# A change to a kernel

A Trainium2 kernel in raw Bass. Each change is traced through the code before it is run; then its result is given, and at the end why.

## The inputs

From the reference program:

~~~python
D_MODEL = 1024
BATCH = 1
SEQ = 128
DEPTH = 1
DEC_BATCH = 1
DEC_SEQ = 2048
PAST_LEN = 128
GRID_W = 64
D_HYENA = 512
D_RET = 512
N_RET_HEADS = 4
RET_HEAD_DIM = D_RET // N_RET_HEADS
RET_CHUNK = 128
SHORT_CONV = 3
FILTER_EMB = 33
FILTER_HIDDEN = 64
N_EXPERTS = 16
EC_CAPACITY_FACTOR = 2
D_EXPERT = 1024
ROPE_BASE = 10000.0
EPS = 1e-6
IN_COLS = 3 * D_HYENA + 4 * D_RET + 2 * D_MODEL
kernel_name = "hybrid_hyena_retention_ec_dit_step"
F32 = jnp.float32
~~~

The reference program's inputs, by name, type and shape:

~~~text
x_prompt: float32 [1, 128, 1024]
x_sample: float32 [1, 2048, 1024]
state_ret_fwd: float32 [1, 1, 4, 128, 128]
state_ret_bwd: float32 [1, 1, 4, 128, 128]
c: float32 [1, 1024]
c_ctx: float32 [1024]
w_mod: float32 [1, 1024, 6144]
b_mod: float32 [1, 6144]
norm1_g: float32 [1, 1024]
w_in: float32 [1, 1024, 5632]
hy_conv_w: float32 [1, 3, 1536]
hy_conv_b: float32 [1, 1536]
hy_f_w1: float32 [1, 33, 64]
hy_f_b1: float32 [1, 64]
hy_f_freq: float32 [1, 64]
hy_f_w2: float32 [1, 64, 64]
hy_f_b2: float32 [1, 64]
hy_f_w3: float32 [1, 64, 1024]
hy_decay: float32 [1, 1024]
hy_bias: float32 [1, 512]
ret_decay_fwd: float32 [1, 4]
ret_decay_bwd: float32 [1, 4]
ret_gn_g: float32 [1, 512]
w_hy_o: float32 [1, 512, 1024]
w_ret_o: float32 [1, 512, 1024]
w_out: float32 [1, 1024, 1024]
norm2_g: float32 [1, 1024]
w_router: float32 [1, 1024, 16]
w_e_gate: float32 [1, 16, 1024, 1024]
w_e_up: float32 [1, 16, 1024, 1024]
w_e_down: float32 [1, 16, 1024, 1024]
norm_f_g: float32 [1024]
~~~

## The kernel

This version passes the check below. Parts that the changes do not touch are left out, as marked.

~~~python
import numpy as np
import concourse.bass as bass
from concourse import mybir
from contextlib import ExitStack
F32 = mybir.dt.float32
I32 = mybir.dt.int32
BF16 = mybir.dt.bfloat16
F32R = mybir.dt.float32r
ALU = mybir.AluOpType
ACT = mybir.ActivationFunctionType
AX = mybir.AxisListType
P = 128
DM = 1024
KT = DM // P
LAT, CTX = 2048, 128
NLAT = LAT // P
NT = NLAT + 1
TOK = LAT + CTX
# ... lines 19 to 21 left out
NE, CAP, CCAP = 16, 2 * LAT // 16, 2 * CTX // 16
# ... lines 23 to 29 left out
        self.sem = sem
        self.steps, self.k, self.next = list(steps), len(steps), 0
# ... lines 32 to 34 left out
    def at(self, rnd, step):
        return (rnd + 2) * self.k + self.steps.index(step) + 1
    def inc(self, step):
        assert self.steps[self.next % self.k] == step, (self.steps[self.next % self.k], step)
        self.next += 1
        return self.sem, 1
# ... lines 41 to 50 left out
def product(pe, out, lhs, rhs, start, stop):
    pe.matmul(out, lhs[0], rhs[0], start=start, stop=False)
    pe.matmul(out, lhs[0], rhs[1], start=False, stop=False)
    return pe.matmul(out, lhs[1], rhs[0], start=False, stop=stop)
def makers(nc, ctx, s, phase):
    sb = lambda n, sh, dt=F32: ctx.enter_context(nc.sbuf_tensor(f"{phase}_{n}", sh, dt))
    pb = lambda n, sh: ctx.enter_context(nc.psum_tensor(f"{phase}_{n}", sh, F32))
    def sem(n):
        s["own"].append(s["stack"].enter_context(nc.semaphore(f"{phase}_{n}")))
        return s["own"][-1]
# ... lines 61 to 64 left out
        for sem in each if isinstance(each, list) else [each]:
            sp.sem_inc(sem, HAD)
def retire(sp, s):
    for sem in s["last"]:
        sp.sem_clear(sem)
def take(v, k):
    return bass.ds(v, k)
# ... lines 72 to 80 left out
    ahead, behind = (32 * j + n2).ravel().astype(f8), (LAT - 32 * j - n2).ravel().astype(f8)
# ... lines 82 to 96 left out
    up = np.zeros((P, 2, P))
# ... lines 98 to 120 left out
    cc = np.concatenate([np.cos(ph), np.sin(ph)], 1)
# ... lines 122 to 126 left out
    pos = np.arange(LAT)
# ... lines 128 to 149 left out
        sb, pb, sem, counted = makers(nc, ctx, s, "filters")
# ... lines 151 to 274 left out
                    pe.wait_ge(ast.sem, ast.at(t, "hid"))
# ... lines 276 to 290 left out
                    pe.wait_ge(ast.sem, ast.at(N2 + h, "hid"))
# ... lines 292 to 418 left out
def layout(x):
# ... lines 420 to 439 left out
    o["state_f"] = c(x["state_ret_fwd"][0, 0].transpose(1, 0, 2).reshape(P, 512))
    o["state_b"] = c(x["state_ret_bwd"][0, 0].transpose(1, 0, 2).reshape(P, 512))
    o["w_hy_o"] = c(x["w_hy_o"][0].reshape(CB, P, DM).transpose(1, 0, 2))
    o["w_ret_o"] = c(x["w_ret_o"][0].reshape(CB, P, DM).transpose(1, 0, 2))
    o["w_out"] = c(x["w_out"][0].reshape(KT, P, DM).transpose(1, 0, 2))
# ... lines 445 to 453 stand in the diff
    return {
        "own": [], "last": [], "stack": ExitStack(), "last_stack": ExitStack(),
        "ident": sb("ident", [P, P]),
# ... lines 457 to 484 left out
def phase_tokens(nc, d, s):
    with ExitStack() as ctx:
        sb, pb, sem, counted = makers(nc, ctx, s, "tokens")
        wh = sb("w_high", [P, 4, KT, 512], F32R)
        wl = sb("w_low", [P, 4, KT, 512], F32R)
# ... lines 490 to 495 left out
        hh = sb("h_high", [P, 2, KT, P], F32R)
        hl = sb("h_low", [P, 2, KT, P], F32R)
# ... lines 498 to 509 left out
        raw = sb("raw", [P, 8])
# ... lines 511 to 518 left out
        ldw, ldc = [sem(f"ld_w{n}") for n in range(3)], sem("ld_c")
# ... lines 520 to 524 left out
        rld = [sem(f"ld_rope{h}") for h in range(2)]
# ... lines 526 to 625 left out
                    pe.wait_ge(AF.sem, AF.at(t, "high"))
                    pe.wait_ge(VF.sem, VF.at(t, "low"))
# ... lines 628 to 673 left out
                    act.wait_ge(PF.sem, PF.at(t - 1, "xT"))
# ... lines 675 to 681 left out
                    act.wait_ge(PF.sem, PF.at(t, "xT"))
                    act.wait_ge(hst, 16 * t + HAD)
                    act.wait_ge(VF.sem, VF.at(t - 1, "low"))
# ... lines 685 to 730 left out
                    v.wait_ge(PF.sem, PF.at(t, "xT"))
                    v.wait_ge(hst, 16 * t + HAD)
                    v.wait_ge(AF.sem, AF.at(t - 1, "high"))
# ... lines 734 to 736 left out
                    v.wait_ge(AF.sem, AF.at(t, "high"))
# ... lines 738 to 761 left out
                    v.wait_ge(VB.sem, VB.at(t, name + "s2"))
# ... lines 763 to 824 left out
        sb, pb, sem, counted = makers(nc, ctx, s, "hyin")
        hh = sb("hT_high", [P, KT, TOK], F32R)
        hl = sb("hT_low", [P, KT, TOK], F32R)
        raw = sb("w_hy", [P, KT, P])
        wh = sb("w_high", [P, 2, KT, P], F32R)
        wl = sb("w_low", [P, 2, KT, P], F32R)
# ... lines 831 to 852 left out
        AW, VW = (counted(f"{n}_w_hy", [f"w{m}" for m in range(3)]) for n in ("act", "dve"))
        ldc = sem("ld_hyc")
# ... lines 855 to 947 left out
                def split(i, m):
                    slot = (3 * i + m) % 2
                    act.wait_ge(wld, i * 48 + 16 * (m + 1))
                    act.wait_ge(PS.sem, PS.at(i, "z04") if m == 2 else PS.at(i - 1, zs[m + 1][4]))
                    act.activation(wh[:, slot].rearrange("p a b -> p (a b)"), raw[:].rearrange("p a b -> p (a b)"),
                                   ACT.Copy).then_inc(*AW.inc(f"w{m}"))
# ... lines 954 to 992 left out
                def split(i, m):
                    slot = (3 * i + m) % 2
                    v.wait_ge(AW.sem, AW.at(i, f"w{m}"))
                    flat = lambda a: a.rearrange("p a b -> p (a b)")
                    v.tensor_tensor(flat(wl[:, slot]), flat(raw[:]), flat(wh[:, slot]).bitcast(F32), ALU.subtract)\
                     .then_inc(*VW.inc(f"w{m}"))
# ... lines 999 to 1044 left out
        sb, pb, sem, counted = makers(nc, ctx, s, "spectrum")
# ... lines 1046 to 1054 left out
        pu = pb("pu", [P, 4, 512])
# ... lines 1056 to 1078 left out
                def load(t, m):
                    sp.dma_start(ks[:, m], pairs("kspec")[take(t, 1)]).then_inc(ld[m], 16)
                    sp.dma_start(us[:, m], pairs("uspec")[take(t, 1)]).then_inc(ld[m], 16)
                    sp.dma_start(tg[:, m], d["tg"][take(t, 1)]).then_inc(ld[m], 16)
# ... lines 1083 to 1112 left out
                def back(t, m):
                    pe.wait_ge(VS.sem, VS.at(t, "p"))
                    pe.wait_ge(AB.sem, AB.at(t - 2, "q"))
                    pe.matmul(pq[:, m % 2, :], tg[:, m, 320:448], a[:, m % 2, :], start=True, stop=True)\
                      .then_inc(*PB.inc("q"))
# ... lines 1118 to 1127 left out
                def back(t, m, k=None):
                    act.wait_ge(PB.sem, PB.at(t, "q"))
                    act.activation(q[:, m % 2, :], pq[:, m % 2, :], ACT.Copy).then_inc(*AB.inc("q"))
# ... lines 1131 to 1160 left out
        sb, pb, sem, counted = makers(nc, ctx, s, "hyout")
# ... lines 1162 to 1170 left out
        pr = sb("pr", [P, 4, 512])
        yc = sb("yc", [P, CB, P])
        py = pb("py", [P, 4, 512])
        pc = pb("pc", [P, 3, 512])
        ldc, stc = sem("ld_c4"), sem("st_c4")
# ... lines 1176 to 1188 left out
                def load(i, h):
                    sp.dma_start(q[:, h], d["qspec"][:, :, take(i * P, P)]).then_inc(ld[h], 16)
                    sp.dma_start(x2[:, h, :], d["x2"][take(i, 1), :, 0:LAT]).then_inc(ld[h], 16)
# ... lines 1192 to 1256 left out
        sb, pb, sem, counted = makers(nc, ctx, s, "retention")
# ... lines 1258 to 1268 left out
        raw = sb("raw5", [P, 8])
# ... lines 1270 to 1283 left out
        ldc = sem("ld_c5")
# ... lines 1285 to 1319 left out
                        sp.wait_ge(GB.sem, GB.at(r - SL, "sum"))
# ... lines 1321 to 1356 left out
                        pe.wait_ge(GB.sem, GB.at(r - 1, "sum"))
# ... lines 1358 to 1365 left out
                def turn(r, h):
                    pe.wait_ge(VB.sem, VB.at(r, "y"))
                    pe.wait_ge(AY.sem, AY.at(r - 2, "yT"))
                    for e in range(HEADS):
                        cut = slice(P * e, P * e + P)
                        mm = pe.transpose(pY[:, h, cut], y[:, h, cut], s["ident"][:])
                    mm.then_inc(*PY.inc("yT"))
# ... lines 1373 to 1402 left out
                def body(r, m, k):
                    h = m % 2
                    act.wait_ge(VB.sem, VB.at(r, "mv3"))
                    act.activation(rstd[:, h, :], mv[:, h, :, 1], ACT.Sqrt, bias=eps[:]).then_inc(*AB.inc("std"))
# ... lines 1407 to 1437 left out
                v.tensor_tensor(mask[:], mask[:], s["ident"][:].unsqueeze(1).broadcast_to([P, HEADS, P]), ALU.add)\
# ... lines 1439 to 1490 left out
                    g.wait_ge(GB.sem, GB.at(r - 1, "sum"))
# ... lines 1492 to 1507 left out
def phase_merge(nc, d, s):
    HC = KT // 2
    ROUNDS = 2 * len(SPANS)
    with ExitStack() as ctx:
        sb, pb, sem, counted = makers(nc, ctx, s, "merge")
        raw = sb("w_gates", [P, KT, 2, P])
        wh = sb("w_gates_high", [P, HC, KT, 2, P], F32R)
        wl = sb("w_gates_low", [P, HC, KT, 2, P], F32R)
        wy = sb("w_y", [P, HC, 2, CB, P])
        hT = sb("hT6", [P, KT, 512])
        hh = sb("hT_high", [P, KT, 512], F32R)
        hl = sb("hT_low", [P, KT, 512], F32R)
        y = sb("y6", [P, 2, 2, CB, 512])
        yc = sb("y_context", [P, 2, CB, CTX])
        gate = sb("gate", [P, 2, 2, 512])
        part = sb("part", [P, 2, 512])
        m = sb("m6", [P, 2, 512])
        pg = pb("pg", [P, 2, 2, 512])
        py = pb("py6", [P, 2, 2, 512])
        gld = sem("ld_gates")
# ... lines 1528 to 1534 left out
        AH = counted("act_split", [f"h{q}" for q in range(KT)])
# ... lines 1536 to 1696 left out
def phase_out(nc, d, s):
    LOOP = NLAT - 2
    with ExitStack() as ctx:
        sb, pb, sem, counted = makers(nc, ctx, s, "out")
        wh = sb("w_out_high", [P, KT, DM], F32R)
        wl = sb("w_out_low", [P, KT, DM], F32R)
        w = sb("w_out", [P, KT, DM])
        wr = sb("w_router", [P, KT, NE])
        gate = sb("gate1", [P, 2, DM])
# ... lines 1706 to 1723 left out
        pr = pb("pr", [P, NE])
# ... lines 1725 to 1739 left out
        with nc.Block() as block:
            @block.sync
            def _(sp):
                had(sp, xst, rst)
                def load(t, h, at):
                    sp.wait_ge(VF.sem, VF.at(t - 2, "low"))
                    sp.dma_start(mT[:, h], d["merged"][:, :, take(at, P)]).then_inc(mld[h], 16)
# ... lines 1747 to 1750 left out
                def stores(t, h, k, more):
                    at, ahead = (t * P, (t + 2) * P) if isinstance(t, int) else (sp.snap(t * P), sp.snap((t + 2) * P))
# ... lines 1753 to 1788 left out
            def _(pe):
# ... lines 1790 to 1793 left out
                    pe.wait_ge(AF.sem, AF.at(t, "high"))
                    pe.wait_ge(VF.sem, VF.at(t, "low"))
# ... lines 1796 to 1804 left out
                def turn(t, h):
                    pe.wait_ge(VB.sem, VB.at(t, "h2"))
                    pe.wait_ge(AB.sem, AB.at(t - 1, "hT"))
                    pe.wait_ge(VB.sem, VB.at(t - 1, "hT"))
                    for q in range(KT):
                        mm = pe.transpose(tp[:, P * q:P * q + P], row[:, h, P * q:P * q + P], s["ident"][:])
                    mm.then_inc(*PB.inc("hT"))
# ... lines 1812 to 1834 left out
            def _(act):
# ... lines 1836 to 1844 left out
                def back(t, h, k, more):
# ... lines 1846 to 1875 left out
            def _(v):
# ... lines 1877 to 1879 left out
                    v.wait_ge(AF.sem, AF.at(t, "high"))
# ... lines 1881 to 1894 left out
                def back(t, h, k, n, more):
# ... lines 1896 to 1929 left out
                for t in range(LOOP + 1, NT + 1):
                    if t < NT:
                        back(t, t % 2, t // 2, int(t == NLAT), t + 2 < NT)
# ... lines 1933 to 1949 stand in the diff
        cand = sb("cand", [P, 2], I32)
        bit = sb("bit", [P, 2], I32)
        cnt = sb("cnt", [P, 2])
        met = sb("met", [P, 2], I32)
        need = sb("need", [P, 2])
        pos = sb("pos", [P, 3, P])
        ends = sb("ends", [P, 2])
        below = sb("below", [P, NLAT, CAP], BF16)
        below_c = sb("below_c", [P, CCAP], BF16)
        ones = sb("ones", [P, 1], BF16)
        ids = sb("ids", [P, 2, 3], I32)
# ... lines 1961 to 1984 stand in the diff
        CG, CP = counted("pool_gather", ["carry"]), counted("pool_add", ["before", "added"])
        spare = sb("spare9", [P, 4])
        R0 = counted("dve_arrange", ["zero", "a0", "a1", "ac", "prob", "thr", "bit"])
        RB = counted("dve_bits", ["cand", "cl", "cc", "met", "bit", "thr"])
        R1 = counted("dve_slots", ["gl", "gc", "need", "tl", "tc", "s0", "s1", "e0", "e1", "lim", "k0", "k1",
# ... lines 1990 to 2010 stand in the diff
                for h in range(2):
# ... lines 2012 to 2017 stand in the diff
                for dst, src in ((seg, d["seg"]), (caps[:], d["caps"]), (slot[:], d["slot"])):
# ... lines 2019 to 2062 stand in the diff
                    pe.wait_ge(RB.sem, RB.at(i, "cc"))
                    pe.matmul(pi[:, 0:2], seg[:, 0:P], cnt[:], start=True, stop=True).then_inc(*QB.inc("sum"))
                for name, ready, half, src in (("above", "gc", 0, cnt), ("ahead", "e1", 1, ends), ("slots", "f1", 1, ends)):
                    pe.wait_ge(R1.sem, R1.at(0, ready))
                    pe.matmul(pi[:, 0:2], seg[:, P * half:P * half + P], src[:], start=True, stop=True)\
# ... lines 2068 to 2074 stand in the diff
                    pe.wait_ge(VM.sem, VM.at(e, "mc"))
                    pe.wait_ge(VI.sem, VI.at(e - 1, "i2"))
                    for half in range(2):
                        for n in range(NLAT):
# ... lines 2079 to 2143 stand in the diff
                AG.give(act)
# ... lines 2145 to 2181 stand in the diff
                for b in range(2):
# ... lines 2183 to 2189 stand in the diff
                v.wait_ge(ldc, 80)
                parts = lambda a, n: a[:, 0:2, :] if n == 0 else a[:, 2, :]
                with v.Fori(0, BITS, 1) as i:
                    v.wait_ge(RB.sem, RB.at(i - 1, "thr"))
                    v.tensor_tensor(cand[:], thr[:], bit[:], ALU.bitwise_or).then_inc(*RB.inc("cand"))
                    v.wait_ge(RB.sem, RB.at(i, "cand"))
                    for n, name in enumerate(("cl", "cc")):
                        v.tensor_scalar(parts(over, n), parts(prob, n), cand[:, n:n + 1].bitcast(F32), 0.0, ALU.is_ge,
                                        ALU.add, accum_out=cnt[:, n:n + 1]).then_inc(*RB.inc(name))
                    v.wait_ge(QB.sem, QB.at(i, "sum"))
# ... lines 2200 to 2223 left out
                v.wait_ge(Q1.sem, Q1.at(0, "ahead"))
# ... lines 2225 to 2230 left out
                v.tensor_tensor(tie[:], tie[:], over[:], ALU.add).then_inc(*R1.inc("sel"))
                done("sel")
                running(tie, "p", "f")
                v.wait_ge(Q1.sem, Q1.at(0, "slots"))
                v.tensor_copy(need[:], pi[:, 0:2]).then_inc(*R1.inc("off"))
                done("off")
                for n in range(2):
# ... lines 2238 to 2244 stand in the diff
                    g, b = n // 2, n % 2
                    v.tensor_scalar(below[:, n, :], slot[:], pos[:, b, take(e * 8 + g, 1)], None, ALU.is_ge)\
                     .then_inc(*VM.inc(f"m{n}"))
                def passed_context(e):
                    v.tensor_scalar(below_c[:], slot[:, 0:CCAP], pos[:, 2, take(e * 8, 1)], None, ALU.is_ge)\
                     .then_inc(*VM.inc("mc"))
                def numbers(e, h, k):
                    v.wait_ge(PI.sem, PI.at(e, "ids"))
                    if not (isinstance(k, int) and k == 0):
                        v.wait_ge(ga, e * 48 - 48)
# ... lines 2255 to 2315 stand in the diff
                g.memset(spare[:], 0.0).then_inc(pc, 1)
                g.wait_ge(pc, 1)
                CG.give(g)
                CP.give(g)
                def carry(steps, name, column):
                    g.tensor_tensor(spare[:, column:column + 1], spare[:, 0:1], spare[:, 0:1], ALU.add)\
                     .then_inc(*steps.inc(name))
# ... lines 2323 to 2329 stand in the diff
                        g.indirect_dma_start(xs[0:m, n, :], None, d["h2"],
                                             bass.IndirectOffsetOnAxis(ap=ids[0:m, h, n:n + 1], axis=0)).then_inc(ga, 16)
                gather(0, 0)
# ... lines 2333 to 2339 stand in the diff
                        g.indirect_dma_start(d["xacc"], bass.IndirectOffsetOnAxis(ap=sids[0:m, h, n:n + 1], axis=0),
                                             ye[0:m, n, :], None, compute_op=ALU.add).then_inc(sc[h], 16)
                    g.wait_ge(sc[h], 48 * (k + 1))
                    carry(CP, "added", 3)
                experts(g, body)
                for h in range(2):
                    g.wait_ge(sc[h], 48 * NE // 2)
def phase_final(nc, d, s):
    SL = 4
    with ExitStack() as ctx:
        sb, pb, sem, counted = makers(nc, ctx, s, "final")
# ... lines 2351 to 2356 left out
        ldc, cv = sem("ld_cf"), sem("consts_f")
# ... lines 2358 to 2366 left out
        with nc.Block() as block:
            @block.sync
            def _(sp):
                had(sp, st)
                def load(t, m):
                    sp.dma_start(x[:, m], d["xacc"][take(t * P, P), :]).then_inc(ld[m], 16)
# ... lines 2373 to 2393 left out
            def _(act):
                AS.give(act)
                act.wait_ge(cv, 1)
                def body(t, m, k):
                    act.wait_ge(ld[m], 16 * (k + 1))
                    act.wait_ge(VS.sem, VS.at(t - SL // 2, "y") if False else VS.at(t - 2, "y"))
                    act.activation(junk[:], x[:, m], ACT.Square, scale=DM ** -0.5, accum_out=rstd[:, m:m + 1])\
                       .then_inc(*AS.inc("sq"))
                    act.wait_ge(AS.sem, AS.at(t, "sq"))
                    act.activation(rstd[:, m:m + 1], rstd[:, m:m + 1], ACT.Sqrt, bias=eps[:]).then_inc(*AS.inc("std"))
                in_loop(act, body)
            @block.vector
            def _(v):
# ... lines 2407 to 2409 left out
                def body(t, m, k):
                    v.wait_ge(AS.sem, AS.at(t, "std"))
                    v.reciprocal(rstd[:, m:m + 1], rstd[:, m:m + 1]).then_inc(*VS.inc("rstd"))
                    v.wait_ge(st[m], 16 * k + HAD)
                    v.wait_ge(VS.sem, VS.at(t, "rstd"))
                    v.scalar_tensor_tensor(y[:, m], x[:, m], rstd[:, m:m + 1], gf[:], ALU.mult, ALU.mult)\
                     .then_inc(*VS.inc("y"))
# ... lines 2417 to 2450 left out
~~~

## The check

Each version is built for the chip and then run in the instruction-level simulator with its race detector on. The run must end, and the outputs must be finite and agree with the reference within bounds. A version can fail by a data race, a semaphore race, a deadlock, NaN or inf, wrong values, a read of memory that it has not written, or a refusal by the build. The simulator fills memory that was never written with NaN and refuses most reads of bytes that still belong to an earlier tile. The race detector takes semaphore waits and drains, with what follows from them, as order. Queue order serves between TensorE's matmuls and transposes, except in the row-tile case below; on another engine it does not order a compute instruction's write after an earlier compute instruction's read, whatever the distance. It also counts as data races, when nothing orders them, two engines on one PSUM bank and 32-partition quadrant, reads included; two matmuls from different row tiles of one tiling mode into one bank and quadrant; and two Pool instructions in which different Q7 cores both read or both write the same 16 partitions, the cores being counted from each operand's start partition. A wait on an engine's compute instruction covers its earlier compute instructions. Most reads of SBUF or PSUM bytes last written under another tensor's name are refused, padding included.

## Change 1, to the kernel above

~~~diff
--- before.py
+++ after.py
@@ -445,9 +445,10 @@
     o["norm2_g"] = c(x["norm2_g"])
     o["norm_f_g"] = c(x["norm_f_g"].reshape(1, DM))
     o["w_router"] = c(x["w_router"][0].reshape(KT, P, NE).transpose(1, 0, 2))
-    o["w_gate"] = c(x["w_e_gate"][0].reshape(NE, KT, P, 4, 256).transpose(0, 3, 2, 1, 4))
-    o["w_up"] = c(x["w_e_up"][0].reshape(NE, KT, P, 4, 256).transpose(0, 3, 2, 1, 4))
-    o["w_down"] = c(x["w_e_down"][0].reshape(NE, 4, 2, P, DM).transpose(0, 1, 3, 2, 4))
+    gate, up = (x[n][0].reshape(NE, KT, P, KT, P).transpose(0, 3, 2, 1, 4).reshape(NE, KT, P, DM)
+                for n in ("w_e_gate", "w_e_up"))
+    rows = {"g": gate, "u": up, "d": x["w_e_down"][0].reshape(NE, KT, P, DM)}
+    o["w_stream"] = c(np.stack([rows[n[0]][:, int(n[1])] for n in STREAM], 1).reshape(NE * NS, P, DM))
     return o
 def persistent(nc, ctx):
     sb = lambda n, sh, dt=F32: ctx.enter_context(nc.sbuf_tensor(n, sh, dt))
@@ -1933,17 +1934,17 @@
                     router(t - 1, (t - 1) % 2)
 SLOTS = CAP + CCAP
 GROUPS = [(0, P), (P, P), (CAP, CCAP)]
-CTX_LO = CAP + 2 * CCAP
-HID = CTX_LO + CCAP + CAP
+STREAM = ["g0", "u0"] + sum([[f"g{f}", f"u{f}", f"d{f - 1}"] for f in range(1, KT)], []) + [f"d{KT - 1}"]
+NS = len(STREAM)
+RING, STAGE = 12, 4
+CTX_HI, CTX_LO, CTX_W = 64, 64 + 2 * CCAP, 64 + P
 def phase_experts(nc, d, s):
     BITS = 30
     with ExitStack() as ctx:
         sb, pb, sem, counted = makers(nc, ctx, s, "experts")
-        wg = sb("wg", [P, 4, KT, 256])
-        wu = sb("wu", [P, 4, KT, 256])
-        wdh = sb("w_down_high", [P, 4, 2, DM], F32R)
-        wdl = sb("w_down_low", [P, 4, 2, DM], F32R)
-        raw = sb("w_down_row", [P, DM])
+        raw = sb("w_raw", [P, STAGE, DM])
+        wh = sb("w_high", [P, RING, DM], F32R)
+        wl = sb("w_low", [P, RING, DM], F32R)
         caps = sb("caps", [P, 2])
         slot = sb("slot", [P, CAP])
         thr = sb("thr", [P, 2], I32)
@@ -1961,24 +1962,24 @@
         sids = sb("sids", [P, 2, 3], I32)
         vals = sb("vals", [P, 2, 3])
         xs = sb("xg", [P, 3, ROW])
-        xT = sb("xT9", [P, KT, SLOTS])
+        xh = sb("xT_high", [P, 2, KT, SLOTS], F32R)
+        xl = sb("xT_low", [P, 2, KT, SLOTS], F32R)
         act_g = sb("act_g", [P, SLOTS])
         full = sb("full", [P, SLOTS])
-        hid = sb("hid", [P, KT, HID], F32R)
-        clow = sb("clow", [CCAP, 512])
+        hh = sb("hid_high", [P, 2, CAP], F32R)
+        hl = sb("hid_low", [P, 2, CAP], F32R)
+        hc = sb("hid_context", [P, 2, CTX_W + 64], F32R)
+        cc = sb("context_rows", [CCAP, 3, 512])
         ye = sb("ye", [P, 3, DM])
         arr, prob, over, tie, scan = (ye[:].rearrange("p a b -> p (a b)")[:, 3 * P * n:3 * P * n + 3 * P]
                                       .rearrange("p (a b) -> p a b", b=P) for n in range(5))
         seg = ye[:].rearrange("p a b -> p (a b)")[:, 15 * P:17 * P]
         gate2 = sb("gate2", [P, 2, DM])
-        pg = pb("pg9", [P, 2, 512])
-        pu = pb("pu9", [P, 2, 512])
-        px = pb("px9", [P, 2, 512])
-        pi = pb("pi9", [P, 512])
+        bank = pb("bank9", [P, 8, 512])
+        pg, pu, pd, pcx, px = bank[:, 0, :], bank[:, 1, :], bank[:, 2:6, :], bank[:, 6, :], bank[:, 7, :]
+        pr, pi = bank[:, 2:4, :], bank[:, 7, SLOTS:SLOTS + 4]
         ldc = sem("ld_c9")
-        gld = [sem(f"ld_g{j}") for j in range(4)]
-        uld = [sem(f"ld_u{j}") for j in range(4)]
-        rld = sem("ld_d")
+        rld = [sem(f"ld_raw{j}") for j in range(STAGE)]
         ga = sem("gather")
         sc = [sem(f"added{h}") for h in range(2)]
         pc = sem("pool_spare")
@@ -1990,21 +1991,21 @@
                                           "sel", "p0", "p1", "f0", "f1", "off", "q0", "q1", "pos", "ones"])
         QB = counted("pe_bits", ["sum"])
         Q1 = counted("pe_route", ["prob", "above", "ahead", "slots", "pos"])
-        PG = counted("pe_gu", [f"{n}{f}" for f in range(KT) for n in "gu"])
+        PW = counted("pe_stream", STREAM)
         PI = counted("pe_ids", ["ids"])
         PX = counted("pe_xT", [f"x{k}" for k in range(KT)])
-        PD = counted("pe_dn", [f"d{n}" for n in range(6)])
+        PD = counted("pe_dn", [f"d{n}" for n in range(4)])
+        AW, VW = counted("act_high", STREAM), counted("dve_low", STREAM)
         AG = counted("act_g", [f"g{f}" for f in range(KT)])
-        AX = counted("act_xT", [f"x{k}" for k in range(KT)])
-        VG = counted("dve_hid", [f"{n}{f}" for f in range(KT) for n in "mlh"])
-        AH = counted("act_hid", [f"h{f}" for f in range(KT)])
-        AW, VW = counted("act_wd", [f"w{f}" for f in range(KT)]), counted("dve_wd", [f"w{f}" for f in range(KT)])
-        AC, VC = counted("act_ctx", ["c0", "c1"]), counted("dve_ctx", ["sum0", "sum1"])
+        AX, VX = (counted(f"{n}_xT", [f"x{k}" for k in range(KT)]) for n in ("act", "dve"))
+        VG = counted("dve_hid", [f"{n}{f}" for f in range(KT) for n in "mlc"])
+        AH = counted("act_hid", [f"{n}{f}" for f in range(KT) for n in "hc"])
+        AC, VC = counted("act_ctx", ["c0", "c1", "c2"]), counted("dve_ctx", ["sum0", "sum1"])
         empty = sem("empty")
         VM = counted("dve_below", [f"m{n}" for n in range(NLAT)] + ["mc"])
         VI = counted("dve_ids", ["i0", "i2"])
-        VX = counted("dve_keep", ["s0", "s2", "v0", "v2"])
-        VD = counted("dve_dn", [f"d{n}" for n in range(6)])
+        VK = counted("dve_keep", ["s0", "s2", "v0", "v2"])
+        VD = counted("dve_dn", [f"d{n}" for n in range(4)] + ["c"])
         LOOP = NE - 2
         def experts(eng, body):
             with eng.Fori(0, LOOP // 2, 1) as i:
@@ -2012,6 +2013,10 @@
                     body(i * 2 + h, h, i, True, True)
             for e in range(LOOP, NE):
                 body(e, e % 2, e // 2, e + 1 < NE, e + 2 < NE)
+        def ahead(e, at):
+            return (e, at) if at < NS else (e + 1, at - NS)
+        def back(e, at):
+            return (e, STREAM[at]) if at >= 0 else (e - 1, STREAM[at + NS])
         with nc.Block() as block:
             @block.sync
             def _(sp):
@@ -2019,44 +2024,26 @@
                     sp.dma_start(dst, src).then_inc(ldc, 16)
                 for n in range(2):
                     sp.dma_start(gate2[:, n, :], d["mod"][n:n + 1, 5 * DM:6 * DM].partition_broadcast(P)).then_inc(ldc, 16)
-                def load_gate(e, j):
-                    sp.dma_start(wg[:, j], d["w_gate"][take(e, 1), j]).then_inc(gld[j], 16)
-                def load_up(e, j):
-                    sp.dma_start(wu[:, j], d["w_up"][take(e, 1), j]).then_inc(uld[j], 16)
-                follow = {2: (load_gate, 0), 3: (load_up, 0), 4: (load_gate, 1), 5: (load_up, 1)}
-                def loads(e, more):
-                    for f in range(KT):
-                        sp.wait_ge(VW.sem, VW.at(e, f"w{f - 1}") if f else VW.at(e - 1, f"w{KT - 1}"))
-                        sp.dma_start(raw[:].unsqueeze(1), d["w_down"][take(e, 1), f // 2, :, f % 2, :].rearrange("e p c -> p e c"))\
-                          .then_inc(rld, 16)
-                        if more and f in follow:
-                            load, j = follow[f]
-                            sp.wait_ge(PG.sem, PG.at(e, f"u{2 * j + 1}"))
-                            load(e + 1, j)
-                    if more:
-                        for j in range(4):
-                            for load in (load_gate, load_up):
-                                if (load, j) not in follow.values():
-                                    sp.wait_ge(PG.sem, PG.at(e, f"u{2 * j + 1}"))
-                                    load(e + 1, j)
-                sp.wait_ge(ldc, 80)
-                for j in range(4):
-                    load_gate(0, j)
-                    load_up(0, j)
-                with sp.Fori(0, NE - 1, 1) as e:
-                    loads(e, True)
-                loads(NE - 1, False)
-                sp.wait_ge(VW.sem, VW.at(NE - 1, f"w{KT - 1}"))
+                def loads(e):
+                    for at in range(NS):
+                        r, name = back(e, at - STAGE)
+                        sp.wait_ge(VW.sem, VW.at(r, name))
+                        sp.dma_start(raw[:, at % STAGE:at % STAGE + 1, :],
+                                     d["w_stream"][take(e * NS + at, 1)].rearrange("e p c -> p e c"))\
+                          .then_inc(rld[at % STAGE], 16)
+                with sp.Fori(0, NE, 1) as e:
+                    loads(e)
+                sp.wait_ge(VW.sem, VW.at(NE - 1, STREAM[-1]))
                 retire(sp, s)
             @block.tensor
             def _(pe):
-                for steps in (PG, PI, PX, PD):
+                for steps in (PW, PI, PX, PD):
                     steps.give(pe)
                 for steps in (QB, Q1):
                     steps.give(pe)
                 pe.wait_ge(R0.sem, R0.at(0, "ac"))
                 for n in range(3):
-                    mm = pe.transpose(px[:, 0, P * n:P * n + P], arr[:, n, :], s["ident"][:])
+                    mm = pe.transpose(pr[:, 0, P * n:P * n + P], arr[:, n, :], s["ident"][:])
                 mm.then_inc(*Q1.inc("prob"))
                 pe.wait_ge(ldc, 80)
                 with pe.Fori(0, BITS, 1) as i:
@@ -2068,7 +2055,7 @@
                       .then_inc(*Q1.inc(name))
                 pe.wait_ge(R1.sem, R1.at(0, "q1"))
                 for n in range(3):
-                    mm = pe.transpose(px[:, 1, P * n:P * n + P], scan[:, n, :], s["ident"][:])
+                    mm = pe.transpose(pr[:, 1, P * n:P * n + P], scan[:, n, :], s["ident"][:])
                 mm.then_inc(*Q1.inc("pos"))
                 pe.wait_ge(R1.sem, R1.at(0, "ones"))
                 def index(e):
@@ -2079,65 +2066,68 @@
                             pe.matmul(pi[:, half:half + 1], below[:, n, P * half:P * half + P], ones[:],
                                       start=(n == 0), stop=(n == NLAT - 1))
                     pe.matmul(pi[0:CCAP, 2:3], below_c[:], ones[:], start=True, stop=True).then_inc(*PI.inc("ids"))
-                def turn(e):
-                    pe.wait_ge(ga, e * 48 + 48)
+                def turn(q, to):
+                    for n, (at, m) in enumerate(GROUPS):
+                        mm = pe.transpose(to[:, at:at + m], xs[0:m, n, P * q:P * q + P], s["ident"][0:m, 0:m])
+                    mm.then_inc(*PX.inc(f"x{q}"))
+                def turn_next(e, q):
+                    if q == 0:
+                        pe.wait_ge(ga, e * 48 + 48)
+                    pe.wait_ge(VX.sem, VX.at(e, f"x{q - 1}") if q else VX.at(e - 1, f"x{KT - 1}"))
+                    turn(q, px)
+                def column(e, h, f, name, to):
+                    at = STREAM.index(f"{name}{f}")
+                    pe.wait_ge(VW.sem, VW.at(e, f"{name}{f}"))
+                    w = at % RING
                     for q in range(KT):
-                        pe.wait_ge(AX.sem, AX.at(e, f"x{q - 2}") if q >= 2 else AX.at(e - 1, f"x{q + KT - 2}"))
-                        if q < 2:
-                            pe.wait_ge(VD.sem, VD.at(e - 2, f"d{4 + q}"))
-                        for n, (at, m) in enumerate(GROUPS):
-                            mm = pe.transpose(px[:, q % 2, at:at + m], xs[0:m, n, P * q:P * q + P],
-                                              s["ident"][0:m, 0:m])
-                        mm.then_inc(*PX.inc(f"x{q}"))
-                def gate_up(e, h, k):
-                    for f in range(KT):
-                        j, c = f // 2, f % 2
-                        if c == 0:
-                            pe.wait_ge(gld[j], (k * 2 + h) * 16 + 16)
-                            pe.wait_ge(uld[j], (k * 2 + h) * 16 + 16)
-                        if f == 0:
-                            pe.wait_ge(AX.sem, AX.at(e, f"x{KT - 1}"))
-                        for w, p, name, steps in ((wg, pg, "g", AG), (wu, pu, "u", VG)):
-                            free = {"g": "g", "u": "m"}[name]
-                            pe.wait_ge(steps.sem, steps.at(e, f"{free}{f - 2}") if f >= 2 else
-                                       steps.at(e - 1, f"{free}{f + KT - 2}"))
-                            for q in range(KT):
-                                mm = pe.matmul(p[:, f % 2, 0:SLOTS], w[:, j, q, P * c:P * c + P], xT[:, q, :],
-                                               start=(q == 0), stop=(q == KT - 1))
-                            mm.then_inc(*PG.inc(f"{name}{f}"))
-                def down(e, h, k, more):
-                    pe.wait_ge(VW.sem, VW.at(e, f"w{KT - 1}"))
-                    pe.wait_ge(VG.sem, VG.at(e, f"h{KT - 1}"))
-                    for n in range(6):
-                        (at, m), c = GROUPS[n // 2], n % 2
-                        if n < 2 and more:
-                            pe.wait_ge(AX.sem, AX.at(e + 1, f"x{KT - 2 + n}"))
-                        if n >= 2:
-                            pe.wait_ge(VD.sem, VD.at(e, f"d{n - 2}"))
-                        elif not more:
-                            pe.wait_ge(VD.sem, VD.at(e - 1, f"d{4 + n}"))
-                        for f in range(KT):
-                            high, low = (x[:, f // 2, f % 2, 512 * c:512 * c + 512] for x in (wdh, wdl))
-                            first, last = f == 0, f == KT - 1
-                            if n < 4:
-                                rows = hid[:, f, at:at + m], hid[:, f, CTX_LO + CCAP + at:CTX_LO + CCAP + at + m]
-                                mm = product(pe, px[0:m, n % 2, :], rows, (high, low), first, last)
-                            else:
-                                rows = hid[:, f, CAP:CTX_LO + CCAP]
-                                pe.matmul(px[0:3 * CCAP, n % 2, :], rows, high, start=first, stop=False)
-                                mm = pe.matmul(px[0:3 * CCAP, n % 2, :], rows, low, start=False, stop=last)
-                        mm.then_inc(*PD.inc(f"d{n}"))
+                        cut = slice(P * q, P * q + P)
+                        mm = product(pe, to[:, 0:SLOTS], (wh[:, w, cut], wl[:, w, cut]), (xh[:, h, q, :], xl[:, h, q, :]),
+                                     q == 0, q == KT - 1)
+                    mm.then_inc(*PW.inc(f"{name}{f}"))
+                def down(e, f):
+                    w, j = STREAM.index(f"d{f}") % RING, f % 2
+                    first, last = f == 0, f == KT - 1
+                    pe.wait_ge(VW.sem, VW.at(e, f"d{f}"))
+                    pe.wait_ge(VG.sem, VG.at(e, f"c{f}"))
+                    for n in range(4):
+                        if first:
+                            pe.wait_ge(VD.sem, VD.at(e - 1, f"d{n}"))
+                        rows, cut = slice(P * (n // 2), P * (n // 2) + P), slice(512 * (n % 2), 512 * (n % 2) + 512)
+                        mm = product(pe, pd[:, n, :], (hh[:, j, rows], hl[:, j, rows]), (wh[:, w, cut], wl[:, w, cut]),
+                                     first, last)
+                        if last:
+                            mm.then_inc(*PD.inc(f"d{n}"))
+                    if first:
+                        pe.wait_ge(VC.sem, VC.at(e - 1, "sum0"))
+                        pe.wait_ge(AC.sem, AC.at(e - 1, "c2"))
+                    for c, at in enumerate((CTX_HI, 0)):
+                        cut = slice(512 * c, 512 * c + 512)
+                        pe.matmul(pcx, hc[:, j, at:at + P], wh[:, w, cut], start=first and c == 0, stop=False)
+                        mm = pe.matmul(pcx, hc[:, j, at:at + P], wl[:, w, cut], start=False, stop=last and c == 1)
+                    mm.then_inc(*PW.inc(f"d{f}"))
                 index(0)
-                turn(0)
+                pe.wait_ge(ga, 48)
+                for q in range(KT):
+                    turn(q, bank[:, q, :])
                 index(1)
                 pe.wait_ge(empty, 1)
                 def body(e, h, k, one, two):
-                    gate_up(e, h, k)
+                    for f in range(KT):
+                        if f == 0:
+                            pe.wait_ge(VX.sem, VX.at(e, f"x{KT - 1}"))
+                        pe.wait_ge(AG.sem, AG.at(e, f"g{f - 1}") if f else AG.at(e - 1, f"g{KT - 1}"))
+                        column(e, h, f, "g", pg)
+                        if one and f >= KT // 2:
+                            turn_next(e + 1, 2 * f - KT)
+                        pe.wait_ge(VG.sem, VG.at(e, f"m{f - 1}") if f else VG.at(e - 1, f"m{KT - 1}"))
+                        column(e, h, f, "u", pu)
+                        if one and f >= KT // 2:
+                            turn_next(e + 1, 2 * f - KT + 1)
+                        if f:
+                            down(e, f - 1)
                     if two:
                         index(e + 2)
-                    if one:
-                        turn(e + 1)
-                    down(e, h, k, one)
+                    down(e, KT - 1)
                 experts(pe, body)
             @block.scalar
             def _(act):
@@ -2145,37 +2135,57 @@
                 AX.give(act)
                 for steps in (AH, AW, AC):
                     steps.give(act)
-                def turned(e):
-                    act.wait_ge(PG.sem, PG.at(e - 1, f"u{KT - 1}"))
-                    for q in range(KT):
-                        act.wait_ge(PX.sem, PX.at(e, f"x{q}"))
-                        act.activation(xT[:, q, :], px[:, q % 2, 0:SLOTS], ACT.Copy).then_inc(*AX.inc(f"x{q}"))
-                turned(0)
+                def split(e, at, k6):
+                    name, r = STREAM[at], at % STAGE
+                    act.wait_ge(rld[r], k6 * 16 + 16 * (at // STAGE + 1))
+                    pe_round, freed = back(e, at - RING)
+                    act.wait_ge(PW.sem, PW.at(pe_round, freed))
+                    act.activation(wh[:, at % RING, :], raw[:, r, :], ACT.Copy).then_inc(*AW.inc(name))
+                def splits(e, f, more):
+                    for at in range(3 * f + 8, 3 * f + 11):
+                        if at < NS or more:
+                            r, to = ahead(e, at)
+                            yield r, to
+                def turned(e, h, q, src):
+                    act.wait_ge(PX.sem, PX.at(e, f"x{q}"))
+                    act.activation(xh[:, h, q, :], src[:, 0:SLOTS], ACT.Copy).then_inc(*AX.inc(f"x{q}"))
+                for at in range(8):
+                    split(0, at, 0)
+                for q in range(KT):
+                    turned(0, 0, q, bank[:, q, :])
                 def body(e, h, k, one, two):
                     for f in range(KT):
-                        act.wait_ge(PG.sem, PG.at(e, f"g{f}"))
+                        todo = list(splits(e, f, one))
+                        for r, to in todo[0:2]:
+                            split(r, to, r * 6)
+                        act.wait_ge(PW.sem, PW.at(e, f"g{f}"))
                         act.wait_ge(VG.sem, VG.at(e, f"m{f - 1}") if f else VG.at(e - 1, f"m{KT - 1}"))
-                        act.activation(act_g[:], pg[:, f % 2, 0:SLOTS], ACT.Silu).then_inc(*AG.inc(f"g{f}"))
+                        act.activation(act_g[:], pg[:, 0:SLOTS], ACT.Silu).then_inc(*AG.inc(f"g{f}"))
+                        if one and f >= KT // 2:
+                            if f == KT // 2:
+                                act.wait_ge(PW.sem, PW.at(e - 1, f"u{KT - 1}"))
+                            turned(e + 1, 1 - h, 2 * f - KT, px)
+                        for r, to in todo[2:3]:
+                            split(r, to, r * 6)
                         act.wait_ge(VG.sem, VG.at(e, f"m{f}"))
-                        if f == 0:
-                            act.wait_ge(PD.sem, PD.at(e - 1, "d5"))
-                        act.activation(hid[:, f, 0:SLOTS], full[:], ACT.Copy).then_inc(*AH.inc(f"h{f}"))
-                        act.wait_ge(rld, e * (16 * KT) + 16 * (f + 1))
-                        act.activation(wdh[:, f // 2, f % 2, :], raw[:], ACT.Copy).then_inc(*AW.inc(f"w{f}"))
-                    if one:
-                        turned(e + 1)
-                    for c in range(2):
-                        act.wait_ge(PD.sem, PD.at(e, f"d{4 + c}"))
-                        act.wait_ge(VD.sem, VD.at(e, "d4") if c else VD.at(e - 1, "d5"))
-                        act.activation(clow[:], px[2 * CCAP:3 * CCAP, c, :], ACT.Copy).then_inc(*AC.inc(f"c{c}"))
+                        act.wait_ge(PW.sem, PW.at(e, f"d{f - 2}") if f >= 2 else PW.at(e - 1, f"d{f + KT - 2}"))
+                        act.activation(hh[:, f % 2, :], full[:, 0:CAP], ACT.Copy).then_inc(*AH.inc(f"h{f}"))
+                        act.activation(hc[:, f % 2, CTX_HI:CTX_HI + CCAP], full[:, CAP:SLOTS], ACT.Copy)\
+                           .then_inc(*AH.inc(f"c{f}"))
+                        if one and f >= KT // 2:
+                            turned(e + 1, 1 - h, 2 * f - KT + 1, px)
+                    act.wait_ge(PW.sem, PW.at(e, f"d{KT - 1}"))
+                    act.wait_ge(VD.sem, VD.at(e - 1, "c"))
+                    for c, at in enumerate((2 * CCAP, 4 * CCAP, 6 * CCAP)):
+                        act.activation(cc[:, c, :], pcx[at:at + CCAP, :], ACT.Copy).then_inc(*AC.inc(f"c{c}"))
                 experts(act, body)
             @block.vector
             def _(v):
-                for steps in (VG, VM, VI, VX, VD, VW, VC):
+                for steps in (VG, VM, VI, VX, VK, VD, VW, VC):
                     steps.give(v)
                 for steps in (R0, RB, R1):
                     steps.give(v)
-                v.memset(hid[:, :, SLOTS:CTX_LO].bitcast(F32), 0.0).then_inc(empty, 1)
+                v.memset(hc[:].bitcast(F32), 0.0).then_inc(empty, 1)
                 v.memset(arr[:], 0.0).then_inc(*R0.inc("zero"))
                 v.wait_ge(R0.sem, R0.at(0, "zero"))
                 lat = s["aff"][:, 0:NLAT, :].rearrange("p (g b) e -> p b e g", b=2)
@@ -2183,7 +2193,7 @@
                     v.tensor_copy(arr[:, b, :].rearrange("p (e g) -> p e g", g=8), lat[:, b]).then_inc(*R0.inc(f"a{b}"))
                 v.tensor_copy(arr[:, 2, 0:P:8], s["aff"][:, NLAT, :]).then_inc(*R0.inc("ac"))
                 v.wait_ge(Q1.sem, Q1.at(0, "prob"))
-                v.tensor_copy(prob[:].rearrange("p a b -> p (a b)"), px[:, 0, 0:3 * P]).then_inc(*R0.inc("prob"))
+                v.tensor_copy(prob[:].rearrange("p a b -> p (a b)"), pr[:, 0, 0:3 * P]).then_inc(*R0.inc("prob"))
                 v.memset(thr[:], 0).then_inc(*R0.inc("thr"))
                 v.memset(bit[:], 1 << (BITS - 1)).then_inc(*R0.inc("bit"))
                 v.wait_ge(R0.sem, R0.at(0, "bit"))
@@ -2238,7 +2248,7 @@
                     v.tensor_scalar(flat(scan, n), flat(scan, n), need[:, n:n + 1], None, ALU.add)\
                      .then_inc(*R1.inc(f"q{n}"))
                 v.wait_ge(Q1.sem, Q1.at(0, "pos"))
-                v.tensor_copy(pos[:].rearrange("p a b -> p (a b)"), px[:, 1, 0:3 * P]).then_inc(*R1.inc("pos"))
+                v.tensor_copy(pos[:].rearrange("p a b -> p (a b)"), pr[:, 1, 0:3 * P]).then_inc(*R1.inc("pos"))
                 v.memset(ones[:], 1.0).then_inc(*R1.inc("ones"))
                 done("ones")
                 def passed(e, n):
@@ -2255,61 +2265,93 @@
                     v.tensor_copy(ids[:, h, 0:2], pi[:, 0:2]).then_inc(*VI.inc("i0"))
                     v.tensor_scalar(ids[0:CCAP, h, 2:3], pi[0:CCAP, 2:3], float(LAT), None, ALU.add)\
                      .then_inc(*VI.inc("i2"))
-                for e in range(2):
-                    v.wait_ge(PI.sem, PI.at(e - 1, "ids"))
-                    for n in range(NLAT):
-                        passed(e, n)
-                    passed_context(e)
-                    numbers(e, e, 0)
-                def body(e, h, k, one, two):
+                def split(e, at):
+                    name = STREAM[at]
+                    v.wait_ge(AW.sem, AW.at(e, name))
+                    v.tensor_tensor(wl[:, at % RING, :], raw[:, at % STAGE, :], wh[:, at % RING, :].bitcast(F32),
+                                    ALU.subtract).then_inc(*VW.inc(name))
+                def turned(e, h, q, src):
+                    v.wait_ge(AX.sem, AX.at(e, f"x{q}"))
+                    v.tensor_tensor(xl[:, h, q, :], src[:, 0:SLOTS], xh[:, h, q, :].bitcast(F32), ALU.subtract)\
+                     .then_inc(*VX.inc(f"x{q}"))
+                def keep(e, h):
                     v.wait_ge(ga, e * 48 + 48)
                     v.wait_ge(CP.sem, CP.at(e - 2, "added"))
                     v.wait_ge(VI.sem, VI.at(e, "i2"))
-                    v.tensor_copy(sids[:, h, 0:2], ids[:, h, 0:2]).then_inc(*VX.inc("s0"))
-                    v.tensor_copy(sids[0:CCAP, h, 2:3], ids[0:CCAP, h, 2:3]).then_inc(*VX.inc("s2"))
+                    v.tensor_copy(sids[:, h, 0:2], ids[:, h, 0:2]).then_inc(*VK.inc("s0"))
+                    v.tensor_copy(sids[0:CCAP, h, 2:3], ids[0:CCAP, h, 2:3]).then_inc(*VK.inc("s2"))
                     v.tensor_copy(vals[:, h, 0:2], xs[:, 0:2, take(e + DM, 1)].rearrange("p a b -> p (a b)"))\
-                     .then_inc(*VX.inc("v0"))
-                    v.tensor_copy(vals[0:CCAP, h, 2:3], xs[0:CCAP, 2, take(e + DM, 1)]).then_inc(*VX.inc("v2"))
+                     .then_inc(*VK.inc("v0"))
+                    v.tensor_copy(vals[0:CCAP, h, 2:3], xs[0:CCAP, 2, take(e + DM, 1)]).then_inc(*VK.inc("v2"))
+                for n in range(NLAT):
+                    passed(0, n)
+                passed_context(0)
+                numbers(0, 0, 0)
+                v.wait_ge(PI.sem, PI.at(0, "ids"))
+                for n in range(NLAT):
+                    passed(1, n)
+                passed_context(1)
+                for at in range(8):
+                    split(0, at)
+                for q in range(KT):
+                    turned(0, 0, q, bank[:, q, :])
+                keep(0, 0)
+                numbers(1, 1, 0)
+                def body(e, h, k, one, two):
                     for f in range(KT):
-                        v.wait_ge(AG.sem, AG.at(e, f"g{f}"))
-                        v.wait_ge(PG.sem, PG.at(e, f"u{f}"))
-                        if f == 0:
-                            v.wait_ge(PD.sem, PD.at(e - 1, "d5"))
-                        v.wait_ge(VG.sem, VG.at(e, f"h{f - 1}") if f else VG.at(e - 1, f"h{KT - 1}"))
-                        v.tensor_tensor(full[:], pu[:, f % 2, 0:SLOTS], act_g[:], ALU.mult)\
-                         .then_inc(*VG.inc(f"m{f}"))
-                        v.wait_ge(VG.sem, VG.at(e, f"m{f}"))
-                        v.wait_ge(AH.sem, AH.at(e, f"h{f}"))
-                        for name, (at, n), to in (("l", (0, CAP), CTX_LO + CCAP), ("h", (CAP, CCAP), CTX_LO)):
-                            v.tensor_tensor(hid[:, f, to:to + n], full[:, at:at + n],
-                                            hid[:, f, at:at + n].bitcast(F32), ALU.subtract).then_inc(*VG.inc(f"{name}{f}"))
-                        v.wait_ge(AW.sem, AW.at(e, f"w{f}"))
-                        v.tensor_tensor(wdl[:, f // 2, f % 2, :], raw[:], wdh[:, f // 2, f % 2, :].bitcast(F32),
-                                        ALU.subtract).then_inc(*VW.inc(f"w{f}"))
-                        if two:
+                        todo = [ahead(e, at) for at in range(3 * f + 8, 3 * f + 11) if at < NS or one]
+                        if f:
+                            for r, to in todo[0:2]:
+                                split(r, to)
+                        if two and f < 6:
                             if f == 0:
                                 v.wait_ge(PI.sem, PI.at(e + 1, "ids"))
                             for n in range(3 * f, min(3 * f + 3, NLAT)):
                                 passed(e + 2, n)
-                            if f == KT - 2:
+                            if f == 5:
                                 passed_context(e + 2)
+                        if one and f == KT // 2:
+                            keep(e + 1, 1 - h)
+                        if one and f >= KT // 2:
+                            turned(e + 1, 1 - h, 2 * f - KT, px)
+                        v.wait_ge(AG.sem, AG.at(e, f"g{f}"))
+                        v.wait_ge(PW.sem, PW.at(e, f"u{f}"))
+                        v.wait_ge(VG.sem, VG.at(e, f"c{f - 1}") if f else VG.at(e - 1, f"c{KT - 1}"))
+                        v.wait_ge(AH.sem, AH.at(e, f"c{f - 1}") if f else AH.at(e - 1, f"c{KT - 1}"))
+                        v.tensor_tensor(full[:], pu[:, 0:SLOTS], act_g[:], ALU.mult).then_inc(*VG.inc(f"m{f}"))
+                        for r, to in todo[2:3] if f else todo[0:1]:
+                            split(r, to)
+                        v.wait_ge(VG.sem, VG.at(e, f"m{f}"))
+                        v.wait_ge(AH.sem, AH.at(e, f"c{f}"))
+                        v.tensor_tensor(hl[:, f % 2, :], full[:, 0:CAP], hh[:, f % 2, :].bitcast(F32), ALU.subtract)\
+                         .then_inc(*VG.inc(f"l{f}"))
+                        v.tensor_tensor(hc[:, f % 2, CTX_LO:CTX_LO + CCAP], full[:, CAP:SLOTS],
+                                        hc[:, f % 2, CTX_HI:CTX_HI + CCAP].bitcast(F32), ALU.subtract)\
+                         .then_inc(*VG.inc(f"c{f}"))
+                        if not f:
+                            for r, to in todo[1:3]:
+                                split(r, to)
+                        if one and f >= KT // 2:
+                            turned(e + 1, 1 - h, 2 * f - KT + 1, px)
                     if two:
                         numbers(e + 2, h, k + 1)
                     v.wait_ge(CP.sem, CP.at(e - 1, "added"))
-                    v.wait_ge(VX.sem, VX.at(e, "v2"))
-                    for n in range(6):
+                    for n in range(4):
                         g, c = n // 2, n % 2
-                        m = GROUPS[g][1]
                         v.wait_ge(PD.sem, PD.at(e, f"d{n}"))
-                        rows = px[0:m, c, :]
-                        if g == 2:
-                            v.wait_ge(AC.sem, AC.at(e, f"c{c}"))
-                            v.tensor_tensor(clow[:], px[0:m, c, :], clow[:], ALU.add).then_inc(*VC.inc(f"sum{c}"))
-                            v.wait_ge(VC.sem, VC.at(e, f"sum{c}"))
-                            rows = clow[:]
-                        v.scalar_tensor_tensor(ye[0:m, g, 512 * c:512 * c + 512], rows, vals[0:m, h, g:g + 1],
-                                               gate2[0:m, g // 2, 512 * c:512 * c + 512], ALU.mult, ALU.mult)\
+                        if n == 0:
+                            v.wait_ge(VK.sem, VK.at(e, "v2"))
+                        v.scalar_tensor_tensor(ye[:, g, 512 * c:512 * c + 512], pd[:, n, :], vals[:, h, g:g + 1],
+                                               gate2[:, 0, 512 * c:512 * c + 512], ALU.mult, ALU.mult)\
                          .then_inc(*VD.inc(f"d{n}"))
+                    v.wait_ge(AC.sem, AC.at(e, "c0"))
+                    v.tensor_tensor(cc[:, 0, :], pcx[0:CCAP, :], cc[:, 0, :], ALU.add).then_inc(*VC.inc("sum0"))
+                    v.wait_ge(AC.sem, AC.at(e, "c2"))
+                    v.tensor_tensor(cc[:, 1, :], cc[:, 1, :], cc[:, 2, :], ALU.add).then_inc(*VC.inc("sum1"))
+                    v.wait_ge(VC.sem, VC.at(e, "sum1"))
+                    v.scalar_tensor_tensor(ye[0:CCAP, 2, :], cc[:, 0:2, :].rearrange("p a b -> p (a b)"),
+                                           vals[0:CCAP, h, 2:3], gate2[0:CCAP, 1, :], ALU.mult, ALU.mult)\
+                     .then_inc(*VD.inc("c"))
                 experts(v, body)
             @block.gpsimd
             def _(g):
@@ -2323,7 +2365,7 @@
                 def gather(e, h):
                     g.wait_ge(VI.sem, VI.at(e, "i2"))
                     g.wait_ge(PX.sem, PX.at(e - 1, f"x{KT - 1}"))
-                    g.wait_ge(VX.sem, VX.at(e - 1, "v2"))
+                    g.wait_ge(VK.sem, VK.at(e - 1, "v2"))
                     g.wait_ge(CG.sem, CG.at(e - 1, "carry"))
                     carry(CG, "carry", 1)
                     for n, (at, m) in enumerate(GROUPS):
@@ -2333,7 +2375,7 @@
                 def body(e, h, k, one, two):
                     if one:
                         gather(e + 1, 1 - h)
-                    g.wait_ge(VD.sem, VD.at(e, "d5"))
+                    g.wait_ge(VD.sem, VD.at(e, "c"))
                     g.wait_ge(CP.sem, CP.at(e - 1, "added"))
                     carry(CP, "before", 2)
                     for n, (at, m) in enumerate(GROUPS):
~~~

### Trace

1. The diff in order.
 - `layout`: `w_gate`/`w_up`/`w_down` become `w_stream`, NE*NS rows.
 - Constants: `STREAM`, `NS`, `RING` 12, `STAGE` 4, `CTX_HI` 64, `CTX_LO` 96, `CTX_W` 192.
 - SBUF: `raw`, `wh`, `wl`, `xh`/`xl`, `hh`/`hl`, `hc`, `cc` replace `wg`, `wu`, `wdh`, `wdl`, `xT`, `hid`, `clow`.
 - PSUM: one `bank` [P,8,512]. pg=0, pu=1, pd=2..5, pcx=6, px=7, and `pi` is bank 7 columns 272:276.
 - Semaphores: `rld[4]`, PW, AW/VW over STREAM, AX/VX, VG m/l/c, AH h/c, AC with 3 steps, VK, VD d0..d3 and c.
 - SP: ring loads; the `ldc` wait goes.
 - PE: `turn`, `turn_next`, `column`, `down`, a new prologue and body.
 - ACT: `split`, `turned`, context copies.
 - DVE: `split`, `turned`, `keep`, hidden split, outputs.
 - Pool: waits renamed to VK and VD "c".

2. Layout and counts. STREAM has 2 + 7*3 + 1 = 24 names, so NS is a multiple of 12 and of 4. Slots `at % RING` and `at % STAGE` therefore keep their meaning across experts. `rld` rises by 6*16 = 96 per expert, and the wait is `k6 * 16 + 16 * (at // STAGE + 1)` with k6 = 6e. For e=0, at=0 that is 16; for e=1, at=0 it is 112. Consistent.

3. Space. Removed: 32768*4 + 4096 + 8704 (`xT`) + 560*8*4 = 17920 (`hid`) + 2048 = 163840 bytes. Added: 16384 + 49152*2 + 17408*2 + 4096 + 2048 + 6144 = 161792. The new version is 2048 bytes smaller. PSUM is 8*2 KiB, exactly full.

4. Could the weight ring be overwritten early? At f, ACT fills indices 3f+8..3f+10, and the freed ones are 3f-4..3f-2: g(f-1), u(f-1), d(f-2). PE issues all of them before column g(f+1), and `act.wait_ge(PW.sem, PW.at(pe_round, freed))` covers each. For f=0 they are -4..-2, the previous expert's. For f=7 they are 17..19, which are g6, d... by index: 17 is g6, 18 is u6, 19 is d5, all available. `raw` is reloaded only after `VW.at(r, name)`, and that subtract itself waits for AW. No overwrite.

5. Does the step order match the counters? DVE at f=0 splits index 8 after m0, then 9 and 10 after c0. At other f it splits two before m and one after. ACT takes two before Silu and one after. Both are in STREAM order, so the `inc` assertions hold.

6. Deadlock in the new interleaving? Body 0, f=4: PE g4, then `turn_next(1,0)` waits ga 96. The gather needs `VI.at(1,"i2")`, from `numbers(1,1,0)` in the prologue, and `VK.at(0,"v2")`, from `keep(0,0)`. ACT copies x0 after Silu g4, and DVE subtracts before m4. PE u4 needs only m3, and x1 needs VX x0. The chain moves forward.

7. Context product. `hc` window 64:192 puts the high part on rows 0..15 and the low part on 32..47; window 0:128 puts them on 64..79 and 96..111. Everything else is zero from the memset, so the two column halves do not mix, and one `start` covers all 128 partitions. `cc` pairs rows 0 with 32 and 64 with 96. The arithmetic works, and start partitions 0/32/64/96 align with quadrants.

8. Bank 7 is shared by `px` and `pi`. Who is on it in the prologue? PE runs `index(0)`, waits ga 48, then `turn(q, bank[:, q, :])` up to q=7, which writes bank 7. Immediately after comes `index(1)`, whose matmuls write `pi[:, half:half + 1]`, also bank 7. Its two waits are `VM.at(1, "mc")` and `VI.at(0, "i2")`.

9. Do those waits cover the readers of bank 7? DVE issues `passed_context(1)`, the "mc" of round 1, before its eight `split(0, at)` calls and before `turned(0, 0, q, ...)`. ACT reads bank 7 in `turned(0, 0, 7, bank[:, 7, :])` after `PX.at(0,"x7")`; DVE reads it after `AX.at(0,"x7")`. Neither AX nor VX x7 is awaited by PE before `index(1)`. PE first waits on `VX.at(e, "x7")` in body 0, after `index(1)`. In the other direction the ACT and DVE reads wait only for x7, which precedes `index(1)` in PE order. So nothing orders the `index(1)` writes with either read.

10. Do disjoint columns rescue it? `px` is read at 0:272 and `pi` lies at 272:276, all 128 partitions. The Trainium skill's PSUM page says TensorE writes against a ScalarE or VectorE read on one bank and quadrant collide even at disjoint columns, and that guarding must be by bank and quadrant. The check counts the same thing. The columns do not help.

11. Does the body repeat it? At f=7 PE issues g7, x6, u7, x7, `down(e, 6)`, then `index(e + 2)`. `down(e, 6)` waits VG c6. The index waits VM "mc" of e+2, issued by DVE at f=5, and VI "i2" of e+1. ACT copies x7 from `px` only after h7/c7, and DVE subtracts it after c7. Again PE writes bank 7 with no wait on those reads, in every expert with `two` true.

12. Remaining bank 7 pairs. `numbers(e+2)` reads `pi` after PI, and the next `px` write waits ga of that gather, which follows VI; ordered. The accumulation bits: index groups end before other use and transposes do not accumulate, so values would be right. The `pr` banks 2 and 3 are read before `passed` fires VM, which `index(0)` awaits; ordered before the turns there.

13. Weighing. Ring, counters, space and arithmetic hold. The bank 7 sharing is unordered on every schedule, first in the prologue (`index(1)` against the ACT and DVE reads of x7), then in each looped expert. The forecast is a data race by PSUM bank conflict.

Verdict before the run: it fails with a data race (chance of passing: 4 in 100).

### Result

The version failed with a data race.

~~~text
PsumBankConflict: PSUM bank conflict (core 0): Activation READ(experts_bank9) and the earlier PE WRITE(experts_bank9) both use PSUM bank 7, partitions 0-31, and nothing orders them: the earlier instruction is PE instruction #7890 and engine Activation is only synchronized with PE instructions through #7858.
Prior Instruction I-10907 :  PE Matmult out=[dt.float32@experts_bank9_set+3857:[[4096, 128], [1, 1]]] in=[dt.bfloat16@experts_ones_set:[[1, 128], [1, 1]], dt.bfloat16@experts_below_set+3968:[[4096, 128], [1, 128]]] start_tensor_calc=False stop_tensor_calc=True tile_size=(128, 128) tile_position=(0, 0) 
Current Instruction I-13632 : ACT Activation wait:S[experts_pe_xT]>=24 out=[dt.float32r@experts_xT_high_set+1904:[[4352, 128], [1, 272]]] in=[dt.float32@experts_bank9_set+3584:[[4096, 128], [1, 272]], 0, 1, 0] func=ActivationFunctionType.Copy  update:S[experts_act_xT]++1
~~~

## Trying a fix

Steps 8, 9 and 11 found it. PE instruction #7890, the `experts_ones` matmul into `pi`, is from the prologue's `index(1)`. Activation's read of `experts_bank9` at 3584, bank 7, is `turned(0, 0, 7, ...)`. Its `experts_pe_xT` wait for 24 reaches only #7858, the x7 transposes.

~~~diff
--- before.py
+++ after.py
@@ -2061,4 +2061,5 @@
                 def index(e):
                     pe.wait_ge(VM.sem, VM.at(e, "mc"))
+                    pe.wait_ge(VX.sem, VX.at(e - 1, f"x{KT - 1}"))
                     pe.wait_ge(VI.sem, VI.at(e - 1, "i2"))
                     for half in range(2):
~~~

VX x7 follows the DVE read and, through AX x7, the ACT read, so one wait in `index` orders `index(1)` and every looped `index(e + 2)` after both. `index(0)` asks for 16, the initial credit. The risk is deadlock, but DVE subtracts x7 before `numbers` waits for PI, and neither x7 read needs the coming index. The banks, rings and counts recounted show no second fault, though left-out lines and numerical bounds leave some doubt. Chance of passing: 88 in 100.

The patched version passed the check.

The pass confirms that one wait in `index` clears the reported pair and opens no deadlock; it was not run on a chip. By the code it cures the fault, giving up only the overlap of `index`, and of the PE work queued behind it, with the x7 reads. Neither the prologue nor the loop instance was tested alone. `index(0)` asking for 16 follows from `at`; that this is "the initial credit" guesses at left-out `give`, though the run bears it out.

## Why change 1 failed

The rule that decides the case is in the check's text and on the Trainium skill's PSUM page: order goes by bank and 32-partition quadrant, whatever the columns. Before the change `pi9` was a PSUM tensor apart from `px9`, so these accesses needed no wait between them. A chip would be harmed whenever the accesses overlap: the page gives `PSUM_COLLISION` and wrong read data.

The trace in hindsight. The forecast was right. Step 9 decided it, and step 10 rightly refused the disjoint columns. The message confirms the prologue pair with the ACT read. The DVE read in step 9 and the loop instance in step 11 follow from the code but were not reported; the patched version's wait, placed inside `index`, covers both.

Step 6 is false in "PE u4 needs only m3": `column` also waits for `VW.at(e, f"{name}{f}")`, here u4. That is STREAM index 12, which DVE splits at f=1, so the chain still advances. The later pass settles the doubts on ring, space and deadlock for the simulator.

To carry over. When separate PSUM tensors are merged into slices of one, list every pair of accesses by two engines that now share a bank and quadrant, reads against reads included, and find what orders each pair, even where the columns are disjoint.
